# A change to a kernel

A Trainium2 kernel in raw Bass. Each change is traced through the code before it is run; then its result is given, and at the end why.

## The inputs

From the reference program:

~~~python
D_MODEL = 1024
BATCH = 1
SEQ = 2048
DEPTH = 1
SSM_HEADS = 16
SSM_HEAD_DIM = 64
SSM_INNER = SSM_HEADS * SSM_HEAD_DIM
SSM_GROUPS = 4
SSM_HEADS_PER_GROUP = SSM_HEADS // SSM_GROUPS
SSM_STATE = 128
SSM_CONV = 4
SSM_CHUNK = 128
SSM_CONV_DIM = SSM_INNER + 2 * SSM_GROUPS * SSM_STATE
ATTN_HEAD_DIM = 64
ATTN_SLOTS = 8
ATTN_PATTERNS = ((128, 1), (512, 4), (2048, 16))
ATTN_GROUPS = len(ATTN_PATTERNS)
ATTN_Q_WIDTH = ATTN_GROUPS * ATTN_SLOTS * ATTN_HEAD_DIM
ATTN_KV_WIDTH = ATTN_SLOTS * ATTN_HEAD_DIM
ATTN_BLOCK = 128
SC_WIDTH = 512
SC_CONV = 3
N_BRANCH = 3
NORM_EPS = 1e-6
SPLITS = (
    SSM_INNER,
    SSM_CONV_DIM,
    SSM_HEADS,
    ATTN_Q_WIDTH,
    ATTN_KV_WIDTH,
    ATTN_KV_WIDTH,
    ATTN_KV_WIDTH,
    SC_WIDTH,
    SC_WIDTH,
    SC_WIDTH,
    SC_WIDTH,
    N_BRANCH * D_MODEL,
)
IN_WIDTH = sum(SPLITS)
SPLIT_OFFSETS = tuple(int(o) for o in np.cumsum(SPLITS)[:-1])
kernel_name = "hybrid_ssd_dilated_attn_shortconv"
def setup_inputs(seed: int = 0) -> dict:
    key = jax.random.key(seed)
    ks = jax.random.split(key, 16)
    def nrm(k, shape, scale):
        return jax.random.normal(k, shape, jnp.float32) * scale
    x = nrm(ks[0], (BATCH, SEQ, D_MODEL), 1.0)
    norm_pre = 1.0 + nrm(ks[1], (DEPTH, D_MODEL), 0.05)
    norm_post = 1.0 + nrm(ks[2], (DEPTH, D_MODEL), 0.05)
    w_in = nrm(ks[3], (DEPTH, D_MODEL, IN_WIDTH), D_MODEL ** -0.5)
    ssm_conv_w = nrm(ks[4], (DEPTH, SSM_CONV, SSM_CONV_DIM), SSM_CONV ** -0.5)
    ssm_conv_b = nrm(ks[5], (DEPTH, SSM_CONV_DIM), 0.01)
    dt0 = jnp.exp(jax.random.uniform(ks[6], (DEPTH, SSM_HEADS), jnp.float32,
                                     math.log(1e-3), math.log(1e-1)))
    dt_bias = dt0 + jnp.log(-jnp.expm1(-dt0))
    a_log = jnp.log(jax.random.uniform(ks[7], (DEPTH, SSM_HEADS), jnp.float32, 1.0, 16.0))
    d_skip = 1.0 + nrm(ks[8], (DEPTH, SSM_HEADS), 0.05)
    ssm_norm = 1.0 + nrm(ks[9], (DEPTH, SSM_INNER), 0.05)
    sc_conv_w = nrm(ks[10], (DEPTH, SC_CONV, SC_WIDTH), SC_CONV ** -0.5)
    p_ssm = nrm(ks[11], (DEPTH, SSM_INNER, D_MODEL), SSM_INNER ** -0.5)
    p_attn = nrm(ks[12], (DEPTH, ATTN_KV_WIDTH, D_MODEL), ATTN_KV_WIDTH ** -0.5)
    p_sc = nrm(ks[13], (DEPTH, SC_WIDTH, D_MODEL), SC_WIDTH ** -0.5)
    w_out = nrm(ks[14], (DEPTH, D_MODEL, D_MODEL), D_MODEL ** -0.5)
    return {"x": x, "norm_pre": norm_pre, "norm_post": norm_post, "w_in": w_in,
            "ssm_conv_w": ssm_conv_w, "ssm_conv_b": ssm_conv_b, "dt_bias": dt_bias,
            "a_log": a_log, "d_skip": d_skip, "ssm_norm": ssm_norm, "sc_conv_w": sc_conv_w,
            "p_ssm": p_ssm, "p_attn": p_attn, "p_sc": p_sc, "w_out": w_out}
def setup_inputs(seed=0):
    import zlib
    import numpy as np
    out = dict(_drawn_inputs(seed))
    spreads = {}
    factors = {'ssm_conv_b': 6.037, 'd_skip': 9.164}
    for name, (base, spread) in spreads.items():
        noise = np.random.default_rng([zlib.crc32(name.encode()), seed]).standard_normal(out[name].shape)
        drawn = base * np.exp(spread * noise) if base else spread * noise
        out[name] = __import__('jax').numpy.asarray(drawn.astype(out[name].dtype))
    for name, factor in factors.items():
        out[name] = (out[name] * factor).astype(out[name].dtype)
    return out
~~~

## The kernel

This version passes the check below. Parts that the changes do not touch are left out, as marked.

~~~python
import itertools
from contextlib import ExitStack
import concourse.bass as bass
from concourse import mybir
F32 = mybir.dt.float32
F32R = mybir.dt.float32r
ALU = mybir.AluOpType
ACT = mybir.ActivationFunctionType
P = 128
SEQ, DM = 2048, 1024
KC = DM // P
TILES = SEQ // P
BANK = 512
# ... lines 14 to 16 left out
HALF = SEQ // 2
# ... lines 18 to 20 left out
PAIR = 2 * HDIM
# ... lines 22 to 35 left out
class Scope:
# ... lines 37 to 41 left out
    def ps(self, name, shape, dt=F32):
        return self.stack.enter_context(self.nc.psum_tensor(name, shape, dt))
    def sem(self, name):
        return self.stack.enter_context(self.nc.semaphore(name))
# ... lines 46 to 94 left out
def projection_stage(nc, w, d, kept, wt, v, v_all, ident, eps, spare):
    BPREP, TSTEP, DT, CHAIN = 1, 9, (41, 44), 46
    with ExitStack() as stack:
# ... lines 98 to 112 left out
        acc = s.ps("p_acc", [P, 8, BANK])
        raw = [wt["raw"][:, 0], wt["raw"][:, 1], raw_b[:, 0], raw_b[:, 1]]
        w_hi, w_lo = wt["w_hi"], wt["w_lo"]
        work = wt["work"][:].rearrange("p a n -> p (a n)")
# ... lines 117 to 142 left out
        sums_made, first_hi, hi_made, w_made, prod = (
            cleared("p_" + n) for n in ("sums_r", "first_hi", "hi_r", "w_made", "prod"))
        p1_made, mixed_in = cleared("p_p1_r"), cleared("p_sums_r2")
        stored = cleared_sems("p_stored", 4)
# ... lines 147 to 149 left out
        summed, std_made, rstd_made, scaled, turned = (
# ... lines 151 to 182 left out
        with nc.Block() as block:
# ... lines 184 to 319 left out
            def _(pool):
# ... lines 321 to 326 left out
                def lo(u, k):
                    pool.wait_ge(hi_made, PRODUCTS * (u - 1) + k + 1)
                    tt(w_lo[:, k], weight(u, k), w_hi[:, k], ALU.subtract).then_inc(w_made, 1)
# ... lines 330 to 338 left out
                def first_set():
                    a11, a12, a21, a22 = (raw[m][:, 4 * k:4 * k + 4].rearrange("p c n -> p (c n)")
                                          for m in range(2) for k in range(2))
                    def split(k):
# ... lines 343 to 385 left out
            def _(pe):
# ... lines 387 to 411 left out
                for u in range(NSETS):
                    half = SETS[u][2]
                    for k in range(PRODUCTS):
# ... lines 415 to 432 left out
                        for c in range(4):
                            hi, lo = (x[:, k, c * P:(c + 1) * P] for x in (w_hi, w_lo))
# ... lines 435 to 831 left out
def ssd_gates_stage(nc, w, d, h, wt, v, ident, eps, spare, first):
    PAIRS, UNITS, ITEMS = TILES // 2, 3 * DM // P, 6
    raw = wt["raw"]
    w_hi, w_lo = (wt[n][:].rearrange("p k n -> p (k n)")[:, :3 * DM].rearrange("p (s c n) -> p s c n", s=3, c=KC)
                  for n in ("w_hi", "w_lo"))
    dt, cs, ecs, elast, wdec, tri, dskip = (v[n] for n in ("dt", "cs", "ecs", "elast", "wdec", "tri", "dskip"))
    with ExitStack() as stack:
# ... lines 839 to 856 left out
        acc = s.ps("s_acc", [P, BANK])
# ... lines 858 to 863 left out
        xdt_ready, xdec_ready, squared, std_made, rstd_made, yn_made, out_made = (
            s.sem(n) for n in ("s_xdt_r", "s_xdec_r", "s_sq_r", "s_std_r", "s_rstd_r", "s_yn_r",
                               "s_out_r"))
        stored, carried = s.sem("s_stored"), s.sem("s_carried")
        raw_loaded, w_hi_made, g_stored = s.sem("s_raw_loaded"), s.sem("s_whi_r"), s.sems("s_g_stored", 2)
# ... lines 869 to 878 left out
        w_made = s.sem("s_w_made")
# ... lines 880 to 885 left out
        with nc.Block() as block:
            @block.sync
            def _(sp):
# ... lines 889 to 905 left out
                def chunks(i, last):
                    for k in range(2):
# ... lines 908 to 923 left out
                        if last and k:
# ... lines 925 to 927 left out
                            sp.dma_start(spare[:, SEQ:].bitcast(F32), d["qs"][4, 0]).then_inc(first["q1"], 16)
                        store_item(i, 3 * k + 2)
                        sp.wait_ge(out_taken, c + 2)
                        sp.dma_start(d["y_ssm"][:, :, bass.ds(c * P, P)].rearrange("b p t -> p b t"), y_out[:]
                                     ).then_inc(stored, 16)
# ... lines 933 to 938 left out
                sp.wait_ge(stored, 16 * TILES + 16)
                for j in range(2):
                    sp.wait_ge(g_stored[j], 16 * UNITS + 16)
            @block.gpsimd
            def _(pool):
                def split(u, slot):
                    pool.wait_ge(raw_loaded, 16 * u - 16)
                    wait_alone(pool, item_made, 2 * u, carried)
                    pool.tensor_copy(w_hi[:, slot], raw[:, 0]).then_inc(w_hi_made, 1)
                    pool.wait_ge(w_hi_made, u)
                    pool.tensor_tensor(w_lo[:, slot], raw[:, 0], w_hi[:, slot], ALU.subtract).then_inc(w_made, 1)
# ... lines 950 to 977 left out
            def _(pe):
# ... lines 979 to 982 left out
                with pe.Fori(0, PAIRS) as i:
                    for k in range(2):
                        c = 2 * i + k
                        b_t, c_t = xbc_t[:, k, 8:12], xbc_t[:, k, 12:16]
                        def gates(half):
                            j, part = 3 * k + half // 2, half % 2
                            slot = (j // 2 + 2) % 3
                            if part == 0:
                                if j % 2 == 0:
                                    pe.wait_ge(w_made, 3 * i + j // 2 + 1)
                                pe.wait_ge(item_taken, ITEMS * i + j + 1)
                            for b in range(4 * part, 4 * part + 4):
                                hi, lo = (h[:, 2 * (j % 2) + b // 4, q, b % 4] for q in range(2))
# ... lines 996 to 1052 left out
            def _(act):
# ... lines 1054 to 1056 left out
                act.sem_inc(stored, 16)
                act.sem_inc(item_taken, 1)
                act.sem_inc(loaded[0], 16)
                act.activation(w_hi[:, 0], raw[:, 0], ACT.Copy).then_inc(w_hi_made, 1)
# ... lines 1061 to 1076 left out
                def chunks(i, last_pair):
                    for k in range(2):
                        c = 2 * i + k
                        def take_item(j):
                            act.wait_ge(item_made, ITEMS * i + j + 5)
                            act.wait_ge(g_stored[j % 2], 48 * i + 16 * (j // 2) + 16)
                            act.activation(g_out[:, j % 2], acc[:], ACT.Copy).then_inc(item_taken, 1)
# ... lines 1084 to 1099 left out
                        last.then_inc(squared, 1)
                        act.wait_ge(squared, c + 1)
                        act.activation(std[:], ss[:], ACT.Sqrt, bias=eps[:], scale=1.0 / GW).then_inc(std_made, 1)
# ... lines 1103 to 1106 left out
                        act.wait_ge(stored, 16 * c + 16)
# ... lines 1108 to 1114 left out
            def _(dve):
# ... lines 1116 to 1118 left out
                dve.sem_inc(w_made, 1)
                dve.wait_ge(w_hi_made, 1)
                dve.tensor_tensor(w_lo[:, 0], raw[:, 0], w_hi[:, 0].bitcast(F32), ALU.subtract).then_inc(w_made, 1)
                dve.wait_ge(norm_loaded, 16)
                tt, stt = dve.tensor_tensor, dve.scalar_tensor_tensor
                with dve.Fori(0, PAIRS) as i:
                    for k in range(2):
                        c = 2 * i + k
                        dve.wait_ge(cb_ready, c + 1)
                        tt(cbm[:], ps_m[:, BANK:].rearrange("p (g l) -> p g l", l=P),
                           tri[:].unsqueeze(1).to_broadcast([P, GROUPS, P]), ALU.mult).then_inc(cbm_ready, 1)
                        dve.wait_ge(cbm_ready, c + 1)
                        def combine(g):
                            dve.wait_ge(decay_made, 4 * c + g + 3)
                            dve.wait_ge(y_made, 4 * c + g + 7)
                            tt(mix[:, g % 2], fall[:, g % 2], cbm[:, g].unsqueeze(1).to_broadcast([P, 4, P]),
                               ALU.mult).then_inc(mix_made, 1)
                        def take(g):
                            at = slice(g * GW, (g + 1) * GW)
                            dve.wait_ge(y_made, 4 * c + g + 9)
                            tt(heads(y[:, at]), heads(ps_y[:, g % 2, 1]), spread(ecs[:, bass.ds(c * HEADS + 4 * g, 4)], 4),
                               ALU.mult).then_inc(yo_ready, 1)
                            dve.wait_ge(yo_ready, 4 * c + g + 1)
                            tt(y[:, at], ps_y[:, g % 2, 0], y[:, at], ALU.add).then_inc(y_taken, 1)
# ... lines 1143 to 1152 left out
                        tt(y[:], y[:], xd[:], ALU.add).then_inc(skip_added, 1)
                        dve.wait_ge(skip_added, c + 1)
                        dve.wait_ge(z_transposed, c + 1)
                        tt(yg[:], ps_x[:], y[:], ALU.mult).then_inc(gated, 1)
                        dve.wait_ge(sdec_ready, c + 1)
                        dve.wait_ge(update_made, c + 2)
                        tt(state[:], ps_m[:], sdec[:], ALU.add).then_inc(state_made, 1)
                        dve.wait_ge(std_made, c + 1)
                        dve.reciprocal(rstd[:], std[:]).then_inc(rstd_made, 1)
                        dve.wait_ge(rstd_made, c + 1)
                        for g in range(GROUPS):
                            at = slice(g * GW, (g + 1) * GW)
                            last = stt(yn[:, at], yg[:, at], rstd[:, g:g + 1], norm_b[:, at], ALU.mult, ALU.mult)
                        last.then_inc(yn_made, 1)
def load_first_block(sp, w, d, raw, y_lo, loaded):
    for c in range(8):
        sp.dma_start(y_lo[c].bitcast(F32), d["y_ssm"][c, :, :HALF]).then_inc(loaded, 16)
    for p, at, n in (("p_ssm", 0, 8), ("p_sc", 8, 4)):
        sp.dma_start(raw[:, at:at + n], w[p][0, :, :P].rearrange("(c p) n -> p c n", p=P)).then_inc(loaded, 16)
def load_weights_of(sp, w, raw, m, branches, loaded):
    for br in branches:
        _, p, at, n = BRANCHES[br]
        sp.dma_start(raw[:, at:at + n], w[p][0, :, m * P:(m + 1) * P].rearrange("(c p) n -> p c n", p=P)
# ... lines 1176 to 1182 stand in the diff
def attention_stage(nc, w, d, ident, raw, y_lo, work, spare, first, split, att_all, handed, att_stored):
    NB, PAIRS = TILES, SLOTS // 2
    dil = [x[1] for x in PATTERNS]
    blocks = [[(r, n) for r in range(x) for n in range(SEQ // x // P)] for x in dil]
    steps = [(g, sl, b) for sl in range(2) for g in range(3) for b in range(0, NB, 2)]
    NS, NV = len(steps), 12
    SPAN = NB // 2
    ALL = NS * PAIRS
    FIRST = NV // 3
# ... lines 1192 to 1199 left out
    with ExitStack() as stack:
        s = Scope(nc, stack)
        q_s = [spare[:, :SEQ], spare[:, SEQ:], s.sb("a_q", [P, SEQ], F32R)[:]]
# ... lines 1203 to 1231 left out
        stored = att_stored
# ... lines 1233 to 1246 left out
        def evacuate(eng, parity, copy, j):
# ... lines 1248 to 1251 left out
            if width(g, b) == width(g, b + 1) == 2 * P:
                copy(probs_t[:, j % 4], ps_t[:, n % 4]).then_inc(t_taken[parity], 1)
            elif width(g, b + 1) == P:
                copy(probs_t[:, j % 4, 1::2], ps_t[:, n % 4, 1::2]).then_inc(t_taken[parity], 1)
            else:
                copy(probs_t[:, j % 4, 1:], ps_t[:, n % 4, 1:]).then_inc(t_taken[parity], 1)
# ... lines 1258 to 1280 left out
        def split_lo(pool, unit, sl):
            pool.wait_ge(k_hi_made, unit + FIRST)
            pool.tensor_tensor(k_lo[:, sl], k_raw, k_hi[:, sl].bitcast(F32), ALU.subtract).then_inc(k_made, 1)
# ... lines 1284 to 1291 left out
        with nc.Block() as block:
            @block.sync
            def _(sp):
# ... lines 1295 to 1300 left out
                def store(i, g):
                    sp.wait_ge(o_taken, 24 * i + 12 + 4 * g + 6)
                    to = d["att"][g, :, i:i + 1]
                    for r in range(stores[g]):
                        if g == 1:
                            n = NB // dil[1]
                            sp.dma_start(to.rearrange("(n p r) o q -> r p n (o q)", p=P, r=dil[1])[r],
                                         att[g][:, r * n:(r + 1) * n]
                                         ).then_inc(stored[g], 16)
                        else:
                            order = "(n p) o q -> p n (o q)" if g == 0 else "(p n) o q -> p n (o q)"
                            sp.dma_start(to.rearrange(order, p=P), att[g]
                                         ).then_inc(stored[g], 16)
                def load_ahead():
# ... lines 1315 to 1317 left out
                    for c in range(4):
                        sp.dma_start(first_sc(work, c), d["y_sc"][c, :, :HALF]).then_inc(handed["sc_loaded"], 16)
                    sp.wait_ge(handed["w"], 1)
# ... lines 1321 to 1339 left out
                sp.wait_ge(stored[0], 16 * stores[0] * (PAIRS + 1))
            @block.gpsimd
            def _(pool):
# ... lines 1343 to 1363 left out
                pool.wait_ge(handed["w_hi"], 1)
                pool.tensor_tensor(next_w_lo, raw[:, :FIRST_W], next_w_hi.bitcast(F32), ALU.subtract).then_inc(handed["w"], 1)
                for c in range(FIRST_Y):
                    pool.wait_ge(handed["y_hi"], c + 1)
                    pool.tensor_tensor(y_lo[c], y_lo[c].bitcast(F32), first_y_hi(spare, c).bitcast(F32), ALU.subtract
                                       ).then_inc(handed["y0"], 1)
# ... lines 1370 to 1447 left out
            def _(act):
                act.sem_inc(exped, 4)
                act.sem_inc(t_taken[1], 2)
                copy = lambda to, of: act.activation(to, of, ACT.Copy)
# ... lines 1452 to 1455 left out
                for j in range(ALL + 2):
# ... lines 1457 to 1469 left out
                    if j == ALL - 20:
                        act.wait_ge(next_loaded, 160)
                        act.wait_ge(s_made, NS + NS // 2 * (2 * PAIRS - 1))
                        copy(next_w_hi, raw[:, :FIRST_W]).then_inc(handed["w_hi"], 1)
                    if j in y_at:
                        c = y_at[j]
                        act.wait_ge(s_made, scored(2 * PAIRS, c * HALF // SEQ))
                        copy(first_y_hi(spare, c), y_lo[c].bitcast(F32)).then_inc(handed["y_hi"], 1)
# ... lines 1478 to 1482 left out
            def _(dve):
# ... lines 1484 to 1486 left out
                for g in range(3):
                    dve.sem_inc(stored[g], 16 * stores[g])
# ... lines 1489 to 1494 left out
                for j in range(ALL + 5):
                    if j < ALL:
                        g, sl, b = steps[j % NS]
                        if j % SPAN == 0:
                            dve.wait_ge(stored[g], 16 * stores[g] * (j // NS + 1))
                        dve.wait_ge(exped, j + 1)
                        dve.wait_ge(s_made, j + 1 + NS)
                        for e in range(2):
                            n = width(g, b + e)
                            last = dve.tensor_tensor_reduce(
                                out=scores[:, j % 4, e, 2 * P - n:], in0=ps_s[:, j % 2, e, 2 * P - n:],
                                in1=bands[g][:, 2 * P - n:], scale=-HDIM ** -0.5, scalar=-NEG, op0=ALU.add, op1=ALU.min,
                                accum_out=att[g][:, b + e, 2 * OUT_W + sl:2 * OUT_W + sl + 1])
                        last.then_inc(masked, 1)
                    if j in v_at and turn_of["v", *v_at[j]] % 2 == 0:
                        evacuate_v(dve, 0, dve.tensor_copy, v_at[j])
                    if 2 <= j < ALL + 2 and turn_of["p", j - 2] % 2 == 0:
                        evacuate(dve, 0, dve.tensor_copy, j - 2)
                    if j >= 6 and j % 2 == 0:
                        grp = j // 2 - 3
                        g, sl, b = steps[2 * grp % NS]
                        dve.wait_ge(o_made, 2 * grp + 6)
                        dve.tensor_copy(att[g][:, b:b + 4, sl * OUT_W:(sl + 1) * OUT_W], ps_o[:, grp % 2, :, :OUT_W]
# ... lines 1518 to 1525 stand in the diff
        y_hi_of_rest, y_lo_of_rest = s.sb("b_yhi", [P, 12, HALF], F32R), s.sb("b_ylo", [P, 8, HALF], F32R)
        y_hi = [first_y_hi(spare, c) for c in range(FIRST_Y)] + [y_hi_of_rest[:, c] for c in range(12)]
        w_hi, w_lo = (x[:].rearrange("p k (c n) -> p k c n", n=P) for x in split_keys)
        att = att_all[:, :N_ATT].rearrange("p (t g a q) -> p t g a q", t=2, g=3, q=PAIR + 4)
        g_t = att_all[:, N_ATT:N_ATT + N_GT].rearrange("p (q t) -> p q t", t=2 * P)
        flat = work[:].rearrange("p k t -> p (k t)")
        gate = flat[:, :3 * HALF].rearrange("p (b t) -> p b t", b=3)
        total = [flat[:, 3 * HALF:], total_odd[:]]
        top = s.sb("b_top", [P, 2, SLOTS])
# ... lines 1535 to 1546 stand in the diff
        y_loaded = s.sems("b_y_loaded", 8)
        gate_loaded, gate_made, acc_made = (s.sems("b_" + n, 3) for n in ("gate_loaded", "gate_r", "acc_r"))
        partial_loaded, raw_loaded = s.sems("b_partial_loaded", 2), handed["raw_loaded"]
        w_hi_made, w_made, y_hi_made, y0_made = (handed[n] for n in ("w_hi", "w", "y_hi", "y0"))
        y1_made, share_made = s.sem("b_y1_r"), s.sem("b_share_r")
        w_first_hi, w_first_made = s.sem("b_wfirst_hi"), s.sem("b_wfirst_r")
        turned = s.sem("b_turned")
        gated = s.sem("b_gated")
        ya_made = s.sem("b_ya_r")
        y_stored = s.sem("b_y_stored")
        summed = s.sem("b_summed")
# ... lines 1558 to 1577 left out
        with nc.Block() as block:
            @block.sync
            def _(sp):
                def load_weights(first, u, branches=None):
                    m = u - (0 if first == 0 else LATE if first < SECOND else SECOND)
                    for br, (_, p, at, n) in enumerate(BRANCHES):
                        if branches is not None and br not in branches:
                            continue
                        if chunks_of(first).start <= at < chunks_of(first).stop:
                            sp.wait_ge(w_made, LATE if first == LATE else LATE + 2 + br if branches is not None else u)
# ... lines 1588 to 1590 left out
                def load_gate(lane, br, m, half):
                    block_of = (0, 2, 1)[br]
                    sp.dma_start(gate[:, lane], d["gates"][bass.ds(NM * block_of + m, 1), :, half * HALF:(half + 1) * HALF
                                                           ].rearrange("o p t -> p (o t)")).then_inc(gate_loaded[lane], 16)
                def load_y(br):
                    y, _, at, n = BRANCHES[br]
                    for c in range(n):
                        sp.dma_start(y_raw[at + c], d[y][c, :, HALF:]).then_inc(y_loaded[(at + c) // 2], 16)
# ... lines 1599 to 1610 left out
                def load_late(u):
                    k = u % 2
                    sp.wait_ge(summed, max(u, LATE + 1))
                    load_gate(k, 2, u - LATE, 0)
                    sp.wait_ge(stored[k], 16 * (u // 2) + 16)
                    sp.dma_start(total[k], total_of(u - LATE, 0)).then_inc(partial_loaded[k], 16)
                for g, stores in enumerate((1, PATTERNS[1][1], 1)):
                    sp.wait_ge(att_stored[g], 16 * stores * (SLOTS // 2 + 1))
                load_att(0)
                for u in range(SECOND):
# ... lines 1621 to 1628 left out
                    for lane, br in lanes(u, k) if merging else ():
                        if u == 0:
                            sp.wait_ge(y0_made, FIRST_SC + lane + 1)
                        sp.wait_ge(summed, u + 1 if u < LATE else max(9, 2 * u - (7 if lane == 2 else 8)))
# ... lines 1633 to 1646 left out
                    if u == SECOND - 1:
                        sp.wait_ge(acc_made[0], SECOND - 2)
# ... lines 1649 to 1655 left out
                    elif FULL <= u < SECOND - 1:
                        load_att(pair + 1)
                    elif u == SECOND - 1:
                        sp.wait_ge(acc_made[1], SECOND - 2)
                        load_y(1)
                        sp.wait_ge(acc_made[2], SECOND - FULL)
                        sp.wait_ge(y_stored, 16 * 4 + 16)
                        load_y(2)
                    sp.wait_ge(summed, u + 2 if u < FULL else 2 * u - 5)
                    sp.dma_start(total_of(m, 0), total[k]).then_inc(stored[k], 16)
                def second_half(i, last):
                    for k in range(2):
                        u = SECOND + 2 * i + k
                        for lane, br in lanes(SECOND, k):
                            sp.wait_ge(summed, 2 * u - (7 if lane == 2 else 8))
# ... lines 1671 to 1676 stand in the diff
                    second_half(i, False)
                for k in range(2):
                    sp.wait_ge(stored[k], 16 * (SECOND // 2) + 16)
                sp.wait_ge(y_stored, 16 * (SECOND - FULL) + 16)
# ... lines 1681 to 1688 stand in the diff
                pool.sem_inc(ya_made, 1)
                pool.sem_inc(w_first_made, 1)
                tt = pool.tensor_tensor
                def split(u, k, at):
                    if at.start == 0:
                        first = slice(0, SSM_N)
                        pool.wait_ge(w_first_hi, whole_unit(u) + 1 if isinstance(u, int) else u - 3)
                        tt(w_lo[:, k, first], raw[:, first], w_hi[:, k, first].bitcast(F32), ALU.subtract
                           ).then_inc(w_first_made, 1)
                        at = slice(SSM_N, at.stop)
                    pool.wait_ge(w_hi_made, u + 1)
                    tt(w_lo[:, k, at], raw_of(u if at.start == 12 else 0, at), w_hi[:, k, at].bitcast(F32), ALU.subtract
                       ).then_inc(w_made, 1)
                def weigh(pair):
                    window = lambda g: halves(0, g)
                    pool.wait_ge(ex_scaled, pair + 1)
                    tt(halves(0, 2), halves(0, 2), share(0, 2), ALU.mult).then_inc(part2_made, 1)
                    pool.wait_ge(part_made, 2 * pair + 1)
                    tt(window(0), window(0), window(1), ALU.add).then_inc(o_half, 1)
                    pool.wait_ge(o_half, pair + 1)
                    pool.wait_ge(part2_made, pair + 1)
                    tt(whole(0), window(0), window(2), ALU.add).then_inc(o_made, 1)
# ... lines 1711 to 1724 left out
            def _(act):
                for k in range(2):
                    act.sem_inc(stored[k], 16)
                act.sem_inc(y_stored, 16)
                act.sem_inc(w_first_hi, 1)
                copy = lambda to, of: act.activation(to, of, ACT.Copy)
                def hi_of_y(chunks):
                    for c in chunks:
                        act.wait_ge(y_loaded[c // 2], 32)
                        copy(y_hi[c], y_raw[c]).then_inc(y_hi_made, 1)
                def split(u, k, at, raw_at):
# ... lines 1736 to 1740 left out
                    if not isinstance(u, int) or v >= FULL:
                        act.wait_ge(acc_made[2], v - FULL + 1)
                    elif v >= LATE:
                        act.wait_ge(acc_made[v % 2], v // 2 + 3)
                    elif v >= 0:
                        act.wait_ge(acc_made[1], v + 1)
                    if at.start == 0:
                        first = slice(0, SSM_N)
                        copy(w_hi[:, k, first], raw[:, first]).then_inc(w_first_hi, 1)
                        act.wait_ge(raw_loaded[1], raw_at[1])
                        at = slice(SSM_N, at.stop)
                    copy(w_hi[:, k, at], raw_of(u if at.start == 12 else 0, at)).then_inc(w_hi_made, 1)
# ... lines 1753 to 1763 left out
                def gates(u, use):
                    for lane, _ in use:
                        n = use_of(lane, u)
                        act.wait_ge(gate_loaded[lane], 16 * n + 16)
                        act.activation(gate[:, lane], gate[:, lane], ACT.Sigmoid).then_inc(gate_made[lane], 1)
                for c in range(FIRST_Y, SSM_N):
                    copy(y_hi[c], y_raw[c]).then_inc(y_hi_made, 1)
                for u in range(SECOND):
                    split(u + 1, (u + 1) % 2, chunks_of(u + 1), [raw_count(u + 1, part) for part in range(2)])
                    if u == 0:
                        act.wait_ge(handed["sc_loaded"], 64)
                        for c in sc_raw:
                            copy(y_hi[c], sc_raw[c]).then_inc(y_hi_made, 1)
# ... lines 1777 to 1779 left out
                    elif u == FULL - 1:
# ... lines 1781 to 1784 left out
                act.wait_ge(acc_made[0], SECOND - 2)
                hi_of_y(range(SSM_N))
                act.wait_ge(acc_made[1], SECOND - 2)
                hi_of_y(range(SSM_N, 12))
                act.wait_ge(acc_made[2], SECOND - FULL)
                hi_of_y(range(12, 16))
                with act.Fori(0, NM // 2 - 1) as i:
                    for k in range(2):
                        u = SECOND + 2 * i + k
                        split(u + 1, 1 - k, chunks_of(SECOND), [16 * u - 48, 32 * u - 144])
                        gates(u, lanes(SECOND, k))
# ... lines 1796 to 1801 stand in the diff
                def products(u, k, first):
                    if first != LATE:
                        pe.wait_ge(w_first_made, u + 1 if first < LATE else u - 3)
                    for lane, br in lanes(first, k):
                        _, _, at, n = BRANCHES[br]
                        if at:
                            pe.wait_ge(w_made, u + 1)
                        pe.wait_ge(acc_taken[lane], use_of(lane, u, first) + 1)
                        steps = [(c, t) for c in range(at, at + n) for t in range(2)]
                        for c, t in sorted(steps, key=lambda x: x[1]) if first == LATE else steps:
                            if first == LATE and c == at:
                                pe.wait_ge(ya_made, 2 * t + 3)
                            if first in (0, SECOND) and t == 0:
                                pe.wait_ge(y1_made if first else y0_made, c + 1)
                            span = slice(t * BANK, (t + 1) * BANK)
                            to = acc[:, lane, span]
                            pe.matmul(to, w_hi[:, k, c], y_hi[c][:, span], start=c == at, stop=False)
                            pe.matmul(to, w_hi[:, k, c], y_lo[c][:, span], start=False, stop=False)
                            last = pe.matmul(to, w_lo[:, k, c], y_hi[c][:, span], start=False, stop=c == at + n - 1)
                        last.then_inc(acc_made[lane], 1)
# ... lines 1822 to 1835 left out
            def _(dve):
                dve.sem_inc(gated, 1)
                dve.sem_inc(summed, 1)
                for lane in range(3):
                    dve.sem_inc(acc_taken[lane], 1)
                tt = dve.tensor_tensor
                def weigh(pair):
# ... lines 1843 to 1865 left out
                    tt(ex[:], ex[:], den[:].unsqueeze(2).to_broadcast([P, 2, 3, SLOTS]), ALU.mult).then_inc(ex_scaled, 1)
                def add_windows(pair):
# ... lines 1868 to 1875 left out
                    tt(window(0), window(0), window(1), ALU.add).then_inc(o1_half, 1)
                    dve.wait_ge(o1_half, pair + 1)
                    tt(whole(1), window(0), window(2), ALU.add).then_inc(o1_made, 1)
                def gate_attention(pair):
                    dve.wait_ge(turned, pair + 2)
                    dve.wait_ge(g_loaded, 16 * (pair + 1))
                    tt(g_t, ps[:], g_t, ALU.mult).then_inc(gated, 1)
# ... lines 1883 to 1885 left out
                def gate_lane(lane, n):
                    dve.wait_ge(acc_made[lane], n + 1)
                    dve.wait_ge(gate_made[lane], n + 1)
                    tt(gate[:, lane], acc[:, lane], gate[:, lane], ALU.mult).then_inc(acc_taken[lane], 1)
                def add_first(n, k, use):
                    dve.wait_ge(stored[k], 16 * use + 16)
                    dve.wait_ge(acc_taken[0], n + 2)
                    dve.wait_ge(acc_taken[1], n + 2)
                    tt(total[k], gate[:, 0], gate[:, 1], ALU.add).then_inc(summed, 1)
                def add_attention(k, lane, n):
                    dve.wait_ge(acc_taken[lane], n + 2)
                    tt(total[k], total[k], gate[:, lane], ALU.add).then_inc(summed, 1)
# ... lines 1898 to 1902 left out
                for u in range(SECOND):
# ... lines 1904 to 1911 left out
                    if not merging:
                        n = use_of(k, u)
                        if u == FULL - 1:
                            weigh(LATE)
                        gate_lane(k, n)
                        dve.wait_ge(partial_loaded[k], 16 * ((u - LATE) // 2 + 1))
                        add_attention(k, k, n)
                        continue
                    gate_lane(0, use_of(0, u))
                    gate_attention(pair)
                    gate_lane(1, use_of(1, u))
                    add_first(use_of(1, u), k, u // 2)
                    if u == SECOND - 1:
                        lo_of_y(range(SSM_N), 12, y1_made)
                    if u >= FULL:
                        gate_lane(2, use_of(2, u))
# ... lines 1928 to 1966 stand in the diff
        y_free = s.sem("o_y_free")
        stored = s.sems("o_stored", 2)
        with nc.Block() as block:
            @block.sync
            def _(sp):
                def load_m(c, k):
                    sp.wait_ge(m_made, c + 1)
                    sp.dma_start(m_raw[k], d["merged"][:, :, bass.ds(c * P, P)].rearrange("b p t -> p b t")
                                 ).then_inc(m_loaded[k], 16)
                def load_x(c, k):
# ... lines 1977 to 1991 stand in the diff
            def _(act):
                def hi(c, k, use):
                    act.wait_ge(m_loaded[k], 16 * use + 16)
                    act.wait_ge(acc_made, c + 1)
                    act.activation(m_hi[:, k], m_raw[k], ACT.Copy).then_inc(m_hi_made, 1)
                def finish(c, k):
                    act.wait_ge(acc_made, c + 3)
                    act.activation(sq[:, k], acc[:, k], ACT.Square, accum_out=ss[:, k:k + 1]).then_inc(squared, 1)
# ... lines 2000 to 2007 stand in the diff
                    for k in range(2):
                        hi(2 * i + k + 1, 1 - k, i + k)
                        finish(2 * i + k, k)
                hi(TILES - 1, 1, TILES // 2 - 1)
                finish(TILES - 2, 0)
                finish(TILES - 1, 1)
            @block.gpsimd
            def _(pool):
                pool.sem_inc(y_free, 2)
                with pool.Fori(0, TILES // 2) as i:
                    for k in range(2):
                        c = 2 * i + k
                        pool.wait_ge(y_made, c + 3)
                        pool.dma_start(out[0, bass.ds(c * P, P), :], y[:, k]).then_inc(stored[k], 16)
                        pool.wait_ge(stored[k], 16 * i + 16)
                        pool.sem_inc(y_free, 1)
            @block.tensor
            def _(pe):
                pe.sem_inc(acc_made, 2)
                def product(c, k):
                    pe.wait_ge(m_made, c + 3)
                    pe.wait_ge(acc_taken, c + 1)
                    for b in range(KC):
                        pe.wait_ge(w_made, b + 1)
# ... lines 2032 to 2037 left out
                    last.then_inc(acc_made, 1)
                with pe.Fori(0, TILES // 2) as i:
# ... lines 2040 to 2042 left out
            def _(dve):
                dve.sem_inc(m_made, 2)
                dve.sem_inc(acc_taken, 2)
                dve.sem_inc(y_made, 2)
                def lo(c, k):
                    dve.wait_ge(m_hi_made, c + 1)
                    dve.tensor_tensor(m_lo[:, k], m_raw[k], m_hi[:, k].bitcast(F32), ALU.subtract).then_inc(m_made, 1)
                def finish(c, k, use):
                    dve.wait_ge(std_made, c + 1)
                    dve.reciprocal(rstd[:, k:k + 1], std[:, k:k + 1]).then_inc(rstd_made, 1)
                    dve.wait_ge(rstd_made, c + 1)
                    dve.wait_ge(y_free, c + 1)
                    dve.scalar_tensor_tensor(y[:, k], acc[:, k], rstd[:, k:k + 1], w_post[:], ALU.mult, ALU.mult
                                             ).then_inc(acc_taken, 1)
# ... lines 2057 to 2064 stand in the diff
                with dve.Fori(0, TILES // 2 - 1) as i:
                    for k in range(2):
                        lo(2 * i + k + 1, 1 - k)
                        finish(2 * i + k, k, i)
                lo(TILES - 1, 1)
                finish(TILES - 2, 0, TILES // 2 - 1)
                finish(TILES - 1, 1, TILES // 2 - 1)
def build(nc, w, out):
    def scratch(name, shape):
        return nc.dram_tensor(name, shape, F32, kind="Internal").ap()
    d = {"h": scratch("s_h", [4, P, 4 * BANK]), "t": scratch("s_t", [4, P, 4 * BANK]), "z": scratch("s_z", [SSM // P, P, SEQ]),
         "xbc": scratch("s_xbc", [16, P, SEQ]), "qs": scratch("s_qs", [12, 2, P, SEQ]),
         "cs": scratch("s_cs", [TILES, HEADS, P]),
         "kv": scratch("s_kv", [8, P, SEQ]),
         "g": scratch("s_g", [4, P, SEQ]), "y_sc": scratch("s_ysc", [4, P, SEQ]),
         "gates": scratch("s_gates", [24, P, SEQ]), "y_ssm": scratch("s_yssm", [8, P, SEQ]),
         "att": scratch("s_att", [3, SEQ, SLOTS // 2, PAIR + 4]),
         "y_attn": scratch("s_yattn", [4, P, SEQ]), "merged": scratch("s_merged", [8, P, SEQ])}
    with ExitStack() as stack:
        s = Scope(nc, stack)
        ident = s.sb("ident", [P, P])
        eps = s.sb("eps", [P, 1])
        work, spare = s.sb("work", [P, 2, SEQ]), s.sb("spare", [P, 2 * SEQ], F32R)
        first = {n: s.sem("first_" + n + "_loaded") for n in ("v", "k", "q0", "q1")}
        with ExitStack() as inner:
            k = Scope(nc, inner)
            kept = k.sb("h_kept", [P, 4, 2, 4, BANK], F32R)
            wt = {"raw": k.sb("raw", [P, 2, KC, P]), "w_hi": k.sb("w_hi", [P, PRODUCTS, BANK], F32R),
                  "w_lo": k.sb("w_lo", [P, PRODUCTS, BANK], F32R), "work": work}
            v_all = k.sb("v_all", [P, 6 * TILES * HEADS])
            v = {n: v_all[:, j * TILES * HEADS:(j + 1) * TILES * HEADS]
# ... lines 2096 to 2098 left out
            projection_stage(nc, w, d, kept, wt, v, v_all, ident, eps, spare)
            ssd_gates_stage(nc, w, d, kept, wt, v, ident, eps, spare, first)
        with ExitStack() as inner:
            k = Scope(nc, inner)
            raw = k.sb("b_raw", [P, 16, P])
            y_lo = k.sb("b_ylo_ssd", [P, 8, HALF], F32R)
            y_lo = [y_lo[:, c] for c in range(8)]
            split = [k.sb("key_hi", [P, 2, SEQ], F32R), k.sb("key_lo", [P, 2, SEQ], F32R)]
            att_all = k.sb("att_all", [P, 2 * TILES * (PAIR + 4)])
            handed = {n: k.sem("handed_" + n) for n in ("w_hi", "w", "y_hi", "y0", "sc_loaded")}
            handed["raw_loaded"] = k.sems("handed_raw_loaded", 2)
            att_stored, stored = k.sems("att_stored", 3), k.sems("total_stored", 2)
# ... lines 2111 to 2119 stand in the diff
    import numpy as np
    import concourse.bacc as bacc
    from concourse.bass_utils import run_bass_kernel_spmd
    nc = bacc.Bacc("TRN2", target_bir_lowering=False, num_devices=1)
    arrays = {name: np.ascontiguousarray(inputs[name]) for name in INS}
    w = {name: nc.dram_tensor(name, a.shape, F32, kind="ExternalInput").ap() for name, a in arrays.items()}
    out = nc.dram_tensor("out", (1, SEQ, DM), F32, kind="ExternalOutput").ap()
    build(nc, w, out)
    return run_bass_kernel_spmd(nc, [arrays], core_ids=[0]).results[0]["out"]
~~~

## The check

Each version is built for the chip and then run in the instruction-level simulator with its race detector on. The run must end, and the outputs must be finite and agree with the reference within bounds. A version can fail by a data race, a semaphore race, a deadlock, NaN or inf, wrong values, a read of memory that it has not written, or a refusal by the build. The simulator fills memory that was never written with NaN and refuses most reads of bytes that still belong to an earlier tile. The race detector takes semaphore waits and drains, with what follows from them, as order. Queue order serves between TensorE's matmuls and transposes, except in the row-tile case below; on another engine it does not order a compute instruction's write after an earlier compute instruction's read, whatever the distance. It also counts as data races, when nothing orders them, two engines on one PSUM bank and 32-partition quadrant, reads included; two matmuls from different row tiles of one tiling mode into one bank and quadrant; and two Pool instructions in which different Q7 cores both read or both write the same 16 partitions, the cores being counted from each operand's start partition. A wait on an engine's compute instruction covers its earlier compute instructions. Most reads of SBUF or PSUM bytes last written under another tensor's name are refused, padding included.

## Change 1, to the kernel above

~~~diff
--- before.py
+++ after.py
@@ -1176,7 +1176,7 @@
                      ).then_inc(loaded[at > 0], 16)
 def first_sc(work, c):
     return work[:].rearrange("p k t -> p (k t)")[:, c * HALF:(c + 1) * HALF]
-FIRST_Y, FIRST_W, W_AHEAD = 4, 12, 3
+FIRST_Y, FIRST_W, W_AHEAD, W_SPLIT = 4, 12, 5, 3
 N_ATT, N_GT = 2 * 3 * (SLOTS // 2) * (PAIR + 4), KV // P * 2 * P
 def first_y_hi(spare, c):
     return spare[:, c * HALF:(c + 1) * HALF]
@@ -1518,8 +1518,8 @@
                                         ).then_inc(o_taken, 1)
 FIRST_SC = 8
 BRANCHES = [("y_ssm", "p_ssm", 0, 8), ("y_sc", "p_sc", 8, 4), ("y_attn", "p_attn", 12, 4)]
-def merge_branches_stage(nc, w, d, ident, raw, y_lo_of_ssd, work, spare, split_keys, att_all, total_odd, handed,
-                         att_stored, stored, out_ahead):
+def merge_branches_stage(nc, w, d, ident, raw, y_lo_of_ssd, work, spare, split_keys, att_all, total_odd, acc,
+                         handed, att_stored, stored, out_ahead, parts):
     NM, UNITS, LATE, FULL, SECOND, SSM_N = DM // P, 20, 4, 8, 12, 8
     with ExitStack() as stack:
         s = Scope(nc, stack)
@@ -1535,12 +1535,11 @@
         low = s.sb("b_low", [P, 2, 3, SLOTS])
         ex = s.sb("b_ex", [P, 2, 3, SLOTS])
         den = s.sb("b_den", [P, 2, SLOTS])
-        acc = s.ps("b_acc", [P, 3, HALF])
         ps = s.ps("b_ps", [P, KV // P, 2 * P])
         y_lo = y_lo_of_ssd + [y_lo_of_rest[:, c] for c in range(8)]
         y_raw = [lo.bitcast(F32) for lo in y_lo]
         sc_raw = {FIRST_SC + c: first_sc(work, c) for c in range(4)}
-        w_ahead = [att_all[:, c * HALF:(c + 1) * HALF] for c in range(W_AHEAD)]
+        ow_hi, ow_raw, m_raw, m_hi, m_lo = output_buffers(raw, work, spare, split_keys, att_all)
         att_loaded, g_loaded, low_made, ex_made, step, ex_scaled, part_made, part2_made, o_half, o_made, ya_hi_made = (
             s.sem("b_" + n) for n in ("att_loaded", "g_loaded", "low_r", "ex_r", "step", "exs_r", "part_r", "part2_r",
                                       "ohalf_r", "o_r", "yahi_r"))
@@ -1671,6 +1670,11 @@
                             load_gate(lane, br, 2 * i + k, 1)
                         if not last:
                             load_weights(SECOND, u + 2)
+                        elif k:
+                            sp.wait_ge(w_made, UNITS)
+                            for c in range(W_SPLIT, W_AHEAD):
+                                sp.dma_start(ow_raw[c], w["w_out"][0, c * P:(c + 1) * P, :]).then_inc(out_ahead[1 + c], 16)
+                            break
                         sp.wait_ge(summed, 2 * u - 5)
                         sp.dma_start(total_of(2 * i + k, 1), total[k]).then_inc(stored[k], 16)
                 with sp.Fori(0, NM // 2 - 1) as i:
@@ -1681,8 +1685,8 @@
                 sp.dma_start(g_t.rearrange("p q t -> p (q t)").rearrange("p (b n) -> p b n", n=P),
                              d["merged"][:, :, :P].rearrange("b p t -> p b t")).then_inc(out_ahead[0], 16)
                 sp.wait_ge(turned, SECOND - FULL + LATE + 1)
-                for c in range(W_AHEAD):
-                    sp.dma_start(w_ahead[c], w["w_out"][0, c * P:(c + 1) * P, :]).then_inc(out_ahead[1 + c], 16)
+                for c in range(W_SPLIT):
+                    sp.dma_start(ow_raw[c], w["w_out"][0, c * P:(c + 1) * P, :]).then_inc(out_ahead[1 + c], 16)
                 second_half(NM // 2 - 1, True)
             @block.gpsimd
             def _(pool):
@@ -1796,6 +1800,12 @@
                 split(UNITS - 1, 1, chunks_of(SECOND), [raw_count(UNITS - 1, part) for part in range(2)])
                 for u in range(UNITS - 2, UNITS):
                     gates(u, lanes(SECOND, 0))
+                act.wait_ge(out_ahead[0], 16)
+                act.wait_ge(acc_made[0], UNITS - 2)
+                copy(m_hi[:, 0], m_raw[0]).then_inc(parts["m_hi"], 1)
+                for c in range(W_SPLIT):
+                    act.wait_ge(out_ahead[1 + c], 16)
+                    copy(ow_hi[c], ow_raw[c]).then_inc(parts["w_hi"], 1)
             @block.tensor
             def _(pe):
                 pe.sem_inc(turned, 1)
@@ -1928,39 +1938,58 @@
                         dve.wait_ge(summed, 2 * u - 6)
                         add_attention(k, 2, use_of(2, u))
                 lo_of_y(range(SSM_N, 16), 12, y1_made)
-                with dve.Fori(0, NM // 2) as i:
+                def second_unit(i, k):
+                    u = SECOND + 2 * i + k
+                    for lane in range(2):
+                        gate_lane(lane, use_of(lane, u))
+                    add_first(use_of(1, u), k, SECOND // 2 + i)
+                    gate_lane(2, use_of(2, u))
+                    dve.wait_ge(summed, 2 * u - 6)
+                    add_attention(k, 2, use_of(2, u))
+                def lo_of_w(c):
+                    dve.wait_ge(parts["w_hi"], c + 1)
+                    tt(y_lo[c], ow_raw[c], ow_hi[c].bitcast(F32), ALU.subtract).then_inc(parts["w"], 1)
+                with dve.Fori(0, NM // 2 - 1) as i:
                     for k in range(2):
-                        u = SECOND + 2 * i + k
-                        for lane in range(2):
-                            gate_lane(lane, use_of(lane, u))
-                        add_first(use_of(1, u), k, SECOND // 2 + i)
-                        gate_lane(2, use_of(2, u))
-                        dve.wait_ge(summed, 2 * u - 6)
-                        add_attention(k, 2, use_of(2, u))
+                        second_unit(i, k)
+                second_unit(NM // 2 - 1, 0)
+                u = UNITS - 1
+                gate_lane(0, use_of(0, u))
+                dve.wait_ge(parts["m_hi"], 1)
+                tt(m_lo[:, 0], m_raw[0], m_hi[:, 0].bitcast(F32), ALU.subtract).then_inc(parts["m"], 1)
+                lo_of_w(0)
+                gate_lane(1, use_of(1, u))
+                add_first(use_of(1, u), 1, UNITS // 2 - 1)
+                for c in range(1, W_SPLIT):
+                    lo_of_w(c)
 def use_of(lane, u, first=None):
     first = first if first is not None else u if isinstance(u, int) else 12
     return u if first < 4 else 4 + (u - 4) // 2 if first < 8 else u - 8 if lane == 2 else u - 2
-def output_stage(nc, w, d, out, eps, raw, y_lo, work, spare, split, att_all, total_stored, out_ahead):
+def output_buffers(raw, work, spare, split, att_all):
+    w_hi = [split[c // 4][:].rearrange("p k (c n) -> p (k c) n", n=DM)[:, c % 4] for c in range(KC)]
+    in_raw, in_work = raw[:].rearrange("p c n -> p (c n)"), work[:].rearrange("p k t -> p (k t)")
+    w_raw = ([att_all[:, c * DM:(c + 1) * DM] for c in range(W_SPLIT)] + [in_raw[:, c * DM:(c + 1) * DM] for c in range(2)]
+             + [in_work[:, c * DM:(c + 1) * DM] for c in range(3)])
+    m_raw = [x.rearrange("p (b n) -> p b n", n=P) for x in (att_all[:, N_ATT:N_ATT + N_GT], in_work[:, 3 * DM:])]
+    m_hi, m_lo = (spare[:, k * SEQ:(k + 1) * SEQ].rearrange("p (k b n) -> p k b n", k=2, n=P) for k in range(2))
+    return w_hi, w_raw, m_raw, m_hi, m_lo
+def output_stage(nc, w, d, out, eps, raw, y_lo, work, spare, split, att_all, total_odd, b_acc, total_stored, out_ahead,
+                 parts):
     with ExitStack() as stack:
         s = Scope(nc, stack)
-        w_hi = [split[c // 4][:].rearrange("p k (c n) -> p (k c) n", n=DM)[:, c % 4] for c in range(KC)]
+        w_hi, w_raw, m_raw, m_hi, m_lo = output_buffers(raw, work, spare, split, att_all)
         w_lo = y_lo
-        in_raw, in_work = raw[:].rearrange("p c n -> p (c n)"), work[:].rearrange("p k t -> p (k t)")
-        w_raw = ([att_all[:, c * DM:(c + 1) * DM] for c in range(W_AHEAD)] + [in_raw[:, c * DM:(c + 1) * DM] for c in range(2)]
-                 + [in_work[:, c * DM:(c + 1) * DM] for c in range(3)])
-        m_raw = [x.rearrange("p (b n) -> p b n", n=P) for x in (att_all[:, N_ATT:N_ATT + N_GT], in_work[:, 3 * DM:])]
-        m_hi, m_lo = (spare[:, k * SEQ:(k + 1) * SEQ].rearrange("p (k b n) -> p k b n", k=2, n=P) for k in range(2))
+        last_gate = work[:].rearrange("p k t -> p (k t)")[:, 2 * HALF:3 * HALF]
         x_sb = s.sb("o_x", [P, 2, DM])
         w_post = s.sb("o_wpost", [P, DM])
         sq = s.sb("o_sq", [P, 2, DM])
         ss, std, rstd = (s.sb(n, [P, 2]) for n in ("o_ss", "o_std", "o_rstd"))
         y = s.sb("o_y", [P, 2, DM])
-        acc = s.ps("o_acc", [P, 2, DM])
+        acc = b_acc[:, :2]
         w_loaded, post_loaded = out_ahead[1:] + s.sems("o_w_loaded", KC - W_AHEAD), s.sem("o_post_loaded")
         m_loaded, x_loaded = [out_ahead[0], s.sem("o_m_loaded")], s.sems("o_x_loaded", 2)
-        w_hi_made, w_made = s.sem("o_whi_r"), s.sem("o_w_made")
-        m_hi_made, squared, std_made, rstd_made = (s.sem("o_" + n) for n in ("mhi_r", "sq_r", "std_r", "rstd_r"))
-        m_made = s.sem("o_m_made")
+        w_hi_made, w_made, m_hi_made, m_made = (parts[n] for n in ("w_hi", "w", "m_hi", "m"))
+        squared, std_made, rstd_made, last_summed = (s.sem("o_" + n) for n in ("sq_r", "std_r", "rstd_r", "last_summed"))
         acc_made = s.sem("o_acc_made")
         acc_taken = s.sem("o_acc_taken")
         y_made = s.sem("o_y_made")
@@ -1977,15 +2006,18 @@
                     sp.wait_ge(y_made, c + 1)
                     sp.dma_start(x_sb[:, k], w["x"][0, bass.ds(c * P, P), :]).then_inc(x_loaded[k], 16)
                 for c in range(W_AHEAD, KC):
+                    if c == KC - 1:
+                        load_m(1, 1)
+                        sp.wait_ge(last_summed, 2)
                     sp.dma_start(w_raw[c], w["w_out"][0, c * P:(c + 1) * P, :]).then_inc(w_loaded[c], 16)
+                sp.dma_start(d["merged"][KC - 1, :, HALF:], total_odd[:]).then_inc(total_stored[1], 16)
                 sp.dma_start(w_post[:], w["norm_post"][0:1, :].to_broadcast([P, DM])).then_inc(post_loaded, 16)
                 for k in range(2):
                     sp.wait_ge(total_stored[k], 16 * (20 // 2) + 16)
                 with sp.Fori(0, TILES // 2 - 1) as i:
                     for k in range(2):
-                        load_m(2 * i + k + 1, 1 - k)
                         load_x(2 * i + k, k)
-                load_m(TILES - 1, 1)
+                        load_m(2 * i + k + 2, k)
                 load_x(TILES - 2, 0)
                 load_x(TILES - 1, 1)
             @block.scalar
@@ -2000,8 +2032,7 @@
                     act.wait_ge(squared, c + 1)
                     act.activation(std[:, k:k + 1], ss[:, k:k + 1], ACT.Sqrt, bias=eps[:], scale=1.0 / DM
                                    ).then_inc(std_made, 1)
-                hi(0, 0, 0)
-                for c in range(KC):
+                for c in range(W_SPLIT, KC):
                     act.wait_ge(w_loaded[c], 16)
                     act.activation(w_hi[c], w_raw[c], ACT.Copy).then_inc(w_hi_made, 1)
                 with act.Fori(0, TILES // 2 - 1) as i:
@@ -2057,8 +2088,10 @@
                     dve.wait_ge(acc_taken, c + 3)
                     dve.wait_ge(x_loaded[k], 16 * use + 16)
                     dve.tensor_tensor(y[:, k], y[:, k], x_sb[:, k], ALU.add).then_inc(y_made, 1)
-                lo(0, 0)
-                for c in range(KC):
+                dve.tensor_tensor(last_gate, b_acc[:, 2], last_gate, ALU.mult).then_inc(last_summed, 1)
+                dve.wait_ge(last_summed, 1)
+                dve.tensor_tensor(total_odd[:], total_odd[:], last_gate, ALU.add).then_inc(last_summed, 1)
+                for c in range(W_SPLIT, KC):
                     dve.wait_ge(w_hi_made, c + 1)
                     dve.tensor_tensor(w_lo[c], w_raw[c], w_hi[c].bitcast(F32), ALU.subtract).then_inc(w_made, 1)
                 dve.wait_ge(post_loaded, 16)
@@ -2111,9 +2144,12 @@
             total_odd = k.sb("total_odd", [P, HALF])
             out_ahead = [k.sem("m_ahead_loaded")] + k.sems("w_ahead_loaded", W_AHEAD)
             attention_stage(nc, w, d, ident, raw, y_lo, work, spare, first, split, att_all, handed, att_stored)
-            merge_branches_stage(nc, w, d, ident, raw, y_lo, work, spare, split, att_all, total_odd, handed, att_stored,
-                                 stored, out_ahead)
-            output_stage(nc, w, d, out, eps, raw, y_lo, work, spare, split, att_all, stored, out_ahead)
+            acc = k.ps("b_acc", [P, 3, HALF])
+            parts = {n: k.sem("first_parts_" + n) for n in ("m_hi", "m", "w_hi", "w")}
+            merge_branches_stage(nc, w, d, ident, raw, y_lo, work, spare, split, att_all, total_odd, acc, handed,
+                                 att_stored, stored, out_ahead, parts)
+            output_stage(nc, w, d, out, eps, raw, y_lo, work, spare, split, att_all, total_odd, acc, stored, out_ahead,
+                         parts)
 INS = ("x", "norm_pre", "norm_post", "w_in", "ssm_conv_w", "ssm_conv_b", "dt_bias", "a_log", "d_skip", "ssm_norm",
        "sc_conv_w", "p_ssm", "p_attn", "p_sc", "w_out")
 def kernel(**inputs):
~~~

### Trace

1. Hunks in order.
- `W_AHEAD` goes from 3 to 5 and `W_SPLIT = 3` is new.
- The merge stage takes `acc` and `parts`. Its own `b_acc` goes, `w_ahead` goes, and `output_buffers` supplies the views.
- SP in `second_half(…, True)` at k=1 waits `w_made`, loads `ow_raw[3]` and `ow_raw[4]`, then breaks before the last store. `ow_raw[0..2]` are loaded before it.
- ScalarE makes `m_hi[:, 0]` and `ow_hi[0..2]` at the end of the merge.
- VectorE unrolls units 18 and 19, makes `m_lo[:, 0]` and `w_lo[0..2]`, and leaves out lane 2 of unit 19.
- The output stage shares `b_acc`, gates and adds lane 2 of unit 19, stores `total_odd`, and issues `load_m(1, 1)` earlier.
- `build` allocates `acc` and the four `parts` semaphores.

2. PSUM: `acc` is 3*1024 fp32 = 12 KiB, six banks; `ps` is 4*256 fp32 = 4 KiB, two banks. Eight in all, allocated after the attention stage returns. The output uses `b_acc[:, :2]`, banks 0 to 3 of it, and the late gate reads `b_acc[:, 2]`, the other two. No bank is shared between the output matmuls and that read.

3. Do `ow_raw[3]` and `ow_raw[4]` overwrite weights still needed? They lie in `raw`. `sp.wait_ge(w_made, UNITS)` is 20. PE uses `w_made >= u + 1`, so 20 is the split of unit 19, the last reader of `raw`. Pool's subtract waited on ScalarE's copy through `w_hi_made`. This closes, within the printed lines.

4. ScalarE's copies. `act.wait_ge(acc_made[0], UNITS - 2)` asks for 18. `use_of(0, 19)` is 17, so the 18th increment is lane 0 of unit 19. `m_hi[:, 0]` covers `spare[:, 0:1024]`, the start of y chunks 0 and 1, used by lane 0 only.
`ow_hi[0]` and `ow_hi[1]` are the k=0 half of `w_hi`, belonging to unit 18. `ow_hi[2]` is the first 1024 columns of k=1, chunks 0 to 7, which unit 19 uses only for lane 0. Matmuls complete in program order, by the Trainium skill's TensorE page, so the wait covers them all.

5. VectorE's new lines. `m_lo[:, 0]` is `spare[:, 2048:3072]`, y chunk 2. `y_lo[0..2]` are lane 0 chunks. `gate_lane(0, use_of(0, u))` waited 18 on `acc_made[0]`, which closes both. Operands are SBUF fp32 and F32R views with equal shapes: `m_raw[0]` and `m_lo[:, 0]` are both [P, 8, 128].

6. Counts across the stages. `parts["m"]` is 1 after the merge, then `dve.sem_inc(m_made, 2)` makes 3, and `product(0)` waits 3. `m_hi` is 1, and `lo(1)` waits 2. `w_hi` is 3, and the loop from c=3 waits 4. `w` is 3, and the product waits up to 8, met by five more.
`load_m(2, 0)` waits `m_made >= 3`. A middle trip, `load_m(8, 0)`, waits 9, meaning `lo(6)` is done. The last, i=6, k=1, is `load_m(15, 1)`, wait 16, meaning `lo(13)`. `hi(15, 1, 7)` waits 128 on `m_loaded[1]`, filled by c = 1, 3, …, 15, eight loads. The counts agree and no cycle appears.

7. The late lane 2 of unit 19. `last_gate` is `work` columns 2048 to 3071, which is `gate[:, 2]`. Its sigmoid and the lane 2 matmuls are issued in the previous Block; what the Block's end emits is not printed, but the next stage already reuses those bytes on that footing. `ow_raw[7]` shares this region, and `sp.wait_ge(last_summed, 2)` precedes its load. `last_summed` is raised by VectorE's first two compute instructions, so SP is not held for ever. `total_odd` is stored after that wait as well.

8. Does the early `load_m(1, 1)` write over anything live? It runs in the loop at c == 7, before `sp.wait_ge(total_stored[k], 16 * (20 // 2) + 16)`. Its destination is `m_raw[1] = in_work[:, 3 * DM:]`, columns 3072 to 4095 of `work`. In the merge, `total = [flat[:, 3 * HALF:], total_odd[:]]`, with HALF = 1024 and the same `work`. So `m_raw[1]` is `total[0]`, byte for byte.

9. Who reads `total[0]` last? Unit 18, in `second_half(3, True)` with k=0. Neither `last`-branch applies, so SP reaches `sp.dma_start(total_of(2 * i + k, 1), total[k]).then_inc(stored[k], 16)`. `stored[0]` starts at 16 and gets ten stores, units 0, 2, …, 18, so this one takes it from 160 to 176.
SP then does k=1, whose waits are on `summed` and `w_made`, and breaks. In the output it loads `w_raw[5]` and `w_raw[6]`, then calls `load_m(1, 1)`.

10. Is any wait for 176 on `stored[0]` ahead of that load? In VectorE, `add_first` for unit 18 has use 9, so it waits 160. Unit 19 waits on `stored[1]` only. `load_m` itself waits only `m_made >= 2`, raised by Pool-free VectorE work and a plain `sem_inc`. `last_summed` is VectorE's, waited after the load. The only wait at 176 is the `total_stored` pair, now below the load. Before the change every `load_m` stood after it.

11. Could issuing both from SP order them? The DMA page of the Trainium skill says two DMAs through one engine or queue are not ordered by that, and the completion semaphore is the ordering a kernel has. A SP drain or Block barrier covers the issue, not the transfer. The code agrees: `load_late` puts `sp.wait_ge(stored[k], 16 * (u // 2) + 16)` before loading into `total[k]`, for this same write after a DMA read. Here that wait is missing, so a DMA write to `work[:, 3072:4096]` is unordered with a DMA read of it.

12. The DRAM side of `load_m(1, 1)` reads columns 128 to 255 of `merged`, stored in the first half; the waits in `add_first` and the 16 * 6 + 16 wait cover those. The late store writes only `merged[7, :, HALF:]`, which is disjoint.

13. Weighing: the counts and the other reused buffers hold up. The one fault is the moved `load_m(1, 1)`, which overwrites `total[0]` with no wait on its last store. A long stretch of work lies between them, so values would likely survive, but the race detector asks for an order and none is printed. The forecast is a data race between the two DMAs on `work`; the remaining doubt is what the Block's end waits for.

Verdict before the run: it fails with a data race (chance of passing: 14 in 100).

### Result

The version passed the check.

## Why change 1 passed

A near version failed with a data race:

~~~text
RaceCondition: Single-core race (core 0)
READ(work) without proper synchronization with prior op WRITE(work) that updates o_w_loaded2 to 16, but this READ only waited on o_w_loaded2 >= 0. The prior op is SDMA packets on HWDGE queue of SP (qSPDynamicHW) engines 0,1,2,3,4,5,6,7,8,9,10,11,12,13,14,15 (#810 on engine 0).
Prior Instruction I-24290 :  SP DMACopy wait:S[o_last_summed]>=1 out=[dt.float32@work_set+2048:[[4096, 128], [1, 1024]]] in=[dt.float32@w_out_set+917504:[[1024, 128], [1, 1024]]] queue=qSPDynamicHW mode=Copy oob_is_err=True cce_op=AluOpType.bypass single_packet=False ant_dge_precooked=True  update:S[o_w_loaded2]+=16
[cut]
~~~

From that version to this one:

~~~diff
--- before.py
+++ after.py
@@ -2008,8 +2008,7 @@
                 for c in range(W_AHEAD, KC):
                     if c == KC - 1:
-                        sp.wait_ge(last_summed, 1)
+                        load_m(1, 1)
+                        sp.wait_ge(last_summed, 2)
                     sp.dma_start(w_raw[c], w["w_out"][0, c * P:(c + 1) * P, :]).then_inc(w_loaded[c], 16)
-                load_m(1, 1)
-                sp.wait_ge(last_summed, 2)
                 sp.dma_start(d["merged"][KC - 1, :, HALF:], total_odd[:]).then_inc(total_stored[1], 16)
                 sp.dma_start(w_post[:], w["norm_post"][0:1, :].to_broadcast([P, DM])).then_inc(post_loaded, 16)
~~~

The easiest break is the late third lane of unit 19. VectorE multiplies into `last_gate`, then reads it in `tt`-style form: `dve.tensor_tensor(total_odd[:], total_odd[:], last_gate, ALU.add).then_inc(last_summed, 1)`. The load of `w_raw[7]` lands on the same columns, 2048 to 3071 of `work`.

The near version issued that load after `sp.wait_ge(last_summed, 1)`, which covers only the multiply. Its message names a write at `work_set+2048` from `w_out_set+917504` (7 * 128 * 1024, so c = 7), holding only `last_summed >= 1`. The READ's own line is cut. Of the printed readers of those columns only that add is left: the multiply is covered by the wait, and the copy and subtract of `w_raw[7]` follow `w_loaded[7]`. Here `sp.wait_ge(last_summed, 2)` stands before the load, so the add is over.

The moved `load_m(1, 1)` also holds. It writes `work` columns 3072 to 4095, which unit 18's store reads as `total[0]`. Both DMAs go out on SP's queue with 128 partitions slowest, hence likely the same split over engines. The Trainium skill's DMA page says that when a later descriptor completes, an earlier one has finished reading, though not writing. That supports this write after a read; whether the detector used this or the unprinted end of the Block is not shown.

On a chip. No chip run of this version is shown, and a pass in the simulator leaves that open.

The trace in hindsight. Step 11 went wrong. It took "two DMAs through one engine or queue are not ordered" as covering every pair. The DMA page's warning concerns a DMA that reads what an earlier one writes; for the earlier DMA's read, within one queue of one engine, it gives the opposite assurance. Step 9 had already shown the earlier access to be a store's read of `total[0]`. The load in `load_late` reads `total_of(u - LATE, 0)`, likely the partial sum that an earlier store counted on `stored[k]` wrote, so its wait covers a read after a write too. Step 11's claim that a drain or Block barrier "covers the issue, not the transfer" rests on nothing printed.

Step 4 has a slip: `m_hi[:, 0]` is `spare[:, 0:1024]`, which is y chunk 0 alone, since HALF is 1024. Its conclusion stands.

Step 7 did close the near version's real risk, naming `sp.wait_ge(last_summed, 2)` before the load of `ow_raw[7]`.

To carry over. When a load is moved over a buffer that another engine still uses, count the semaphore to that engine's last access to it, read or write: here the add that reads `last_gate`, not the multiply that writes it. For a load after a store on one queue, separate the store's read of SBUF from its write before calling the pair unordered.
